# A change to a kernel

A Trainium2 kernel in raw Bass. Each change is traced through the code before it is run; then its result is given, and at the end why.

## The inputs

From the reference program:

~~~python
D_MODEL = 1024
BATCH = 1
SEQ = 256
DEPTH = 2
N_EVEN = (DEPTH + 1) // 2
N_ODD = DEPTH // 2
HEAD_DIM = 64
N_HEADS = D_MODEL // HEAD_DIM
N_KV_HEADS = 4
GROUP = N_HEADS // N_KV_HEADS
Q_WIDTH = N_HEADS * HEAD_DIM
KV_WIDTH = N_KV_HEADS * HEAD_DIM
QKV_WIDTH = Q_WIDTH + 2 * KV_WIDTH
WINDOW = 128
BLOCK = 128
NEG_INF = -1e30
POOL_WINDOWS = (2, 4, 8, 16)
N_POOL_GROUPS = len(POOL_WINDOWS)
POOL_GROUP_DIM = D_MODEL // N_POOL_GROUPS
D_FF = 2816
N_EXPERTS = 8
TOP_K = 2
D_FF_EXPERT = 3584
RMS_EPS = 1e-5
kernel_name = "hybrid_swa_sink_alibi_pool_moe_trunk"
_drawn_inputs = setup_inputs
def setup_inputs(seed: int = 0) -> dict:
    key = jax.random.key(seed)
    ks = jax.random.split(key, 24)
    f32 = jnp.float32
    nrm = lambda k, shape, scale: jax.random.normal(k, shape, f32) * scale
    gain = lambda k, shape: 1.0 + 0.05 * jax.random.normal(k, shape, f32)
    return {
        "x": jax.random.normal(ks[0], (BATCH, SEQ, D_MODEL), f32),
        "attn_norm": gain(ks[1], (N_EVEN, D_MODEL)),
        "attn_w_qkv": nrm(ks[2], (N_EVEN, D_MODEL, QKV_WIDTH), D_MODEL ** -0.5),
        "attn_sinks": nrm(ks[3], (N_EVEN, N_HEADS), 0.5),
        "attn_w_o": nrm(ks[4], (N_EVEN, Q_WIDTH, D_MODEL), Q_WIDTH ** -0.5),
        "ffn_norm": gain(ks[5], (N_EVEN, D_MODEL)),
        "ffn_w_gate": nrm(ks[6], (N_EVEN, D_MODEL, D_FF), D_MODEL ** -0.5),
        "ffn_w_up": nrm(ks[7], (N_EVEN, D_MODEL, D_FF), D_MODEL ** -0.5),
        "ffn_w_down": nrm(ks[8], (N_EVEN, D_FF, D_MODEL), D_FF ** -0.5),
        "pool_norm": gain(ks[9], (N_ODD, D_MODEL)),
        "pool_w": nrm(ks[10], (N_ODD, N_POOL_GROUPS, POOL_GROUP_DIM, POOL_GROUP_DIM), POOL_GROUP_DIM ** -0.5),
        "pool_scale": gain(ks[11], (N_ODD, D_MODEL)),
        "moe_norm": gain(ks[12], (N_ODD, D_MODEL)),
        "moe_w_router": nrm(ks[13], (N_ODD, D_MODEL, N_EXPERTS), D_MODEL ** -0.5),
        "moe_w_gate": nrm(ks[14], (N_ODD, N_EXPERTS, D_MODEL, D_FF_EXPERT), D_MODEL ** -0.5),
        "moe_w_up": nrm(ks[15], (N_ODD, N_EXPERTS, D_MODEL, D_FF_EXPERT), D_MODEL ** -0.5),
        "moe_w_down": nrm(ks[16], (N_ODD, N_EXPERTS, D_FF_EXPERT, D_MODEL), D_FF_EXPERT ** -0.5),
        "final_norm": gain(ks[17], (D_MODEL,)),
    }
def setup_inputs(seed=0):
    import zlib
    import numpy as np
    out = dict(_drawn_inputs(seed))
    spreads = {}
    factors = {}
    for name, (base, spread) in spreads.items():
        noise = np.random.default_rng([zlib.crc32(name.encode()), seed]).standard_normal(out[name].shape)
        drawn = base * np.exp(spread * noise) if base else spread * noise
        out[name] = __import__('jax').numpy.asarray(drawn.astype(out[name].dtype))
    for name, factor in factors.items():
        out[name] = (out[name] * factor).astype(out[name].dtype)
    return out
~~~

## The kernel

This version passes the check below. Parts that the changes do not touch are left out, as marked.

~~~python
from contextlib import ExitStack
import concourse.bass as bass
from concourse import mybir
F32 = mybir.dt.float32
I32 = mybir.dt.int32
U32 = mybir.dt.uint32
ALU = mybir.AluOpType
ACT = mybir.ActivationFunctionType
AX_X = mybir.AxisListType.X
P = 128
BANK = 512
D, S, T = 1024, 256, 2
KD = D // P
# ... lines 14 to 16 left out
NE, FE = 8, 3584
# ... lines 18 to 23 left out
FFN_TILES = (6, 6, 5, 5)
NFT = sum(FFN_TILES)
FH = FE // 2
FJ = FH // 4
NI = FH // P
ID = NI // 2
BASE, EXT = 64, 32
CAP = BASE + EXT
ROUNDS = -(-S // CAP)
NIT = ROUNDS * NE
# ... lines 34 to 38 left out
assert NFT * P == F0 and PER_IT % SLOTS == 0 and ID * D == SLOT and KD * 2 * FJ == SLOT
# ... lines 40 to 46 left out
class Steps:
    def __init__(self, eng, sem):
        self.eng, self.sem, self.n, self.loop = eng, sem, 0, 0
    def step(self, ins):
        ins.then_inc(self.sem, 1)
        self.n += 1
    def wait(self):
        self.eng.wait_ge(self.sem, self.n + self.loop)
    def link(self, ins):
        self.step(ins)
        self.wait()
def trunk_kernel(nc, x, norm_gains, attn_w_qkv, attn_sinks, attn_w_o, ffn_w_gate, ffn_w_up,
                 ffn_w_down, pool_w, pool_scale, moe_w_router, moe_w_gate,
                 moe_w_up, moe_w_down, final_norm, out):
    with ExitStack() as ctx:
        def sb(name, shape, dt=F32):
            return ctx.enter_context(nc.sbuf_tensor(name, shape, dt))
        def sem(name):
            return ctx.enter_context(nc.semaphore(name))
        bank = [ctx.enter_context(nc.psum_tensor(f"bank{i}", [P, BANK], F32)) for i in range(8)]
# ... lines 67 to 76 stand in the diff
        iota_f = sb("iota_f", [P, CAP])
        slot_id = sb("slot_id", [P, 2 * P])
        eps_t = sb("eps_t", [P, 1])
        warm = sb("warm", [P, 1])
        ssq = sb("ssq", [P, T])
        std = sb("std", [P, T])
        rstd = sb("rstd", [P, T])
        def part(t, at, *shape):
            n = 1
            for d in shape:
                n *= d
            v = t[:, at:at + n]
            if len(shape) == 2:
                v = v.rearrange("p (a b) -> p a b", a=shape[0])
            elif len(shape) == 3:
                v = v.rearrange("p (a b c) -> p a b c", a=shape[0], b=shape[1])
            elif len(shape) == 4:
                v = v.rearrange("p (a b c d) -> p a b c d", a=shape[0], b=shape[1], c=shape[2])
            return v
        prob = [part(ring[4], 2048 * u, 2, 4, 2 * P) for u in range(2)]
        pT = part(ring[4], 4096, 2, 2, 4, P)
        kT = part(ring[4], 6144, 2, S)
        vv = part(ring[4], 6656, T, KVW)
        hT = part(ring[5], 0, KD, S)
        qT = part(ring[5], 2048, 8, S)
        oT = part(ring[5], 4096, 8, S)
        dist = part(ring[5], 6144, 2 * P)
        iota_w = part(ring[5], 6400, 2 * P)
        iota_i = part(ring[5], 6656, 2 * P).bitcast(I32)
        aT = part(arena, 0, NFT, S)
        silu0 = part(arena, 5632, 2, S)
        band = part(arena, 6144, 4, S + P)
# ... lines 109 to 127 stand in the diff
        esink = sb("esink", [P, 2, 8])
        rden = sb("rden", [P, 2, 8])
        lg = sb("lg", [P, T, NE])
        top = sb("top", [P, T, 8])
        topi = sb("topi", [P, T, 8], U32)
        gate2 = sb("gate2", [P, T, 4])
        pick = sb("pick", [P, T, 2, NE])
        mask = sb("mask", [P, T, NE])
        comb = sb("comb", [P, T, NIT + 1])
        slot = sb("slot", [P, T, NIT + 1])
        cnt = sb("cnt", [P, NE])
        key = sb("key", [P, NE])
        ranked = sb("ranked", [P, NE])
        order = sb("order", [P, NE], U32)
        OVER, COL = NIT + 2, NIT + 3
        flagf = sb("flagf", [P, COL + NIT + 1])
        flags = sb("flags", [P, COL + NIT + 1], I32)
# ... lines 145 to 148 left out
        final_in = sem("final_in")
        full = [sem(f"full{i}") for i in range(SLOTS)]
        pool_step = sem("pool_step")
# ... lines 152 to 157 stand in the diff
        dist_ready = sem("dist_ready")
        zeros_ready = sem("zeros_ready")
        pw_scaled = sem("pw_scaled")
        egate_ready = sem("egate_ready")
        disp_part = sem("disp_part")
# ... lines 163 to 183 left out
        down0_done = sem("down0_done")
        pooled = sem("pooled")
# ... lines 186 to 196 left out
        disp_ready = sem("disp_ready")
        dispw_ready = sem("dispw_ready")
        gather_done = sem("gather_done")
        xg_ready = sem("xg_ready")
# ... lines 201 to 211 left out
        hidx_ready = sem("hidx_ready")
# ... lines 213 to 220 left out
        y_ready = sem("y_ready")
        yx_ready = sem("yx_ready")
        ctr_done = sem("ctr_done")
        sc_ready = sem("sc_ready")
        scat_done = sem("scat_done")
        xadd_done = sem("xadd_done")
# ... lines 227 to 267 left out
        def _(sp):
# ... lines 269 to 318 left out
            with sp.If(over > 0):
                for r in range(1, ROUNDS):
                    with sp.Fori(0, NE, 1) as i:
                        load_expert(i + r * NE, sp.value_load(flags[0:1, bass.ds(i + COL, 1)],
                                                              min_val=0, max_val=NE - 1))
                sp.wait_ge(gate_done, 4 * NIT)
                sp.wait_ge(gatex_done, 4 * NIT)
            with sp.Else():
# ... lines 327 to 335 left out
        def _(pool):
            own = Steps(pool, pool_step)
            def select(t, pattern, base, mult, op, fill):
                own.link(nc.gpsimd.affine_select(out=t, in_=t, compare_op=op, fill=fill, base=base,
                                                 pattern=pattern, channel_multiplier=mult))
            own.step(nc.gpsimd.memset(eps_t[:, :], EPS))
            own.link(nc.gpsimd.memset(ident[:, :], 0.0))
            nc.gpsimd.affine_select(out=ident[:, :], in_=ident[:, :], compare_op=ALU.not_equal, fill=1.0,
                                    base=0, pattern=[[-1, P]], channel_multiplier=1).then_inc(ident_ready, 1)
            pool.wait_ge(ident_ready, 1)
            own.link(nc.gpsimd.iota(iota_i, pattern=[[-1, 2 * P]], base=P, channel_multiplier=1))
            own.link(nc.gpsimd.tensor_copy(dist[:, :], iota_i))
# ... lines 348 to 356 stand in the diff
            for b in (0, P + BASE):
                own.link(nc.gpsimd.tensor_copy(slot_id[:, b:b + BASE], iota_f[:, 0:BASE]))
            for b in range(BASE, P + BASE, EXT):
                own.link(nc.gpsimd.tensor_copy(slot_id[:, b:b + EXT], iota_f[:, BASE:CAP]))
            own.link(nc.gpsimd.memset(flagf[:, :], 0.0))
            nc.gpsimd.memset(flagf[:, COL + NIT:COL + NIT + 1], float(NIT)).then_inc(const_ready, 1)
            pool.wait_ge(band_counts, 1)
            for g, w in enumerate(WINDOWS):
                b0 = band[:, g, 0:S]
                b1 = band[:, g, S:S + P]
                for b, n in ((b0, S), (b1, P)):
                    select(b, [[1, n]], 0, -1, ALU.is_ge, 0.0)
# ... lines 369 to 381 stand in the diff
            own = Steps(act, act_step)
            def preload(func):
                own.wait()
                own.step(nc.scalar.activation(warm[:, :], eps_t[:, :], func))
            act.wait_ge(ident_ready, 1)
            own.step(nc.scalar.activation(warm[:, :], eps_t[:, :], ACT.Sqrt))
            def norm(q, t):
# ... lines 389 to 392 left out
                own.link(nc.scalar.activation(nrm[:, t, :], xres[:, t, :], ACT.Square,
# ... lines 394 to 406 left out
            def exps(u, n):
                act.wait_ge(negm_ready, u + 1)
                w0 = P if n == 0 else 0
                for h in range(8):
                    pr = prob[u % 2][:, h // 4, h % 4, w0:]
                    own.step(nc.scalar.activation(pr, pr, ACT.Exp, bias=negm[:, u % 2, h:h + 1],
# ... lines 413 to 459 left out
            def flag(at):
                one = flags[0:1, at:at + 1] if isinstance(at, int) else flags[0:1, bass.ds(at, 1)]
                return act.value_load(one, min_val=0, max_val=1)
            def expert(it):
                ext = flag(it + 1)
                for j in range(4):
                    act.wait_ge(gate_done, 4 * it + j + 1)
                    if j >= 2:
                        act.wait_ge(hid_ready, 4 * it + j - 1)
                    nc.scalar.activation(sil[:, j % 2, :], bank[2 * (j % 2)][:, 0:FJ],
# ... lines 470 to 481 stand in the diff
                                             ACT.Copy).then_inc(oddu_ready, 1)
                    with act.Else():
                        act.sem_inc(oddg_ready, 1)
                        act.sem_inc(silx_ready, 1)
                        act.sem_inc(oddu_ready, 1)
                for b in (0, 2):
                    act.wait_ge(htr_done, 4 * it + b + 1)
                    i, n = 4 * b, min(4, NI - 4 * b)
                    nc.scalar.activation(hg[:, i:i + n, :],
                                         bank[HTR_BANK[b]][:, 0:n * P].rearrange("p (i s) -> p i s", i=n),
                                         ACT.Copy).then_inc(hgA_ready, 1)
                with act.If(ext > 0):
                    act.wait_ge(hxtr_done, 2 * it + 1)
                    nc.scalar.activation(hgx[:, 0:7, :],
                                         bank[6][:, 0:7 * 64].rearrange("p (i s) -> p i s", i=7),
                                         ACT.Copy).then_inc(hgxA_ready, 1)
                with act.Else():
                    act.sem_inc(hgxA_ready, 1)
                act.wait_ge(ctr_done, it + 2)
                nc.scalar.activation(sc[:, :, :], bank[4][:, :].rearrange("p (a q) -> p a q", a=4),
                                     ACT.Copy).then_inc(sc_ready, 1)
                act.wait_ge(down_done, 4 * it + 4)
                nc.scalar.activation(y[0:64, 0, :], bank[2][0:64, :], ACT.Copy).then_inc(y_ready, 1)
            for it in range(NE):
                expert(it)
            over = act.value_load(flags[0:1, OVER:OVER + 1], min_val=0, max_val=1)
            with act.If(over > 0):
                with act.Fori(NE, NIT, 1) as it:
                    expert(it)
            with act.Else():
                pass
            preload(ACT.Sqrt)
            for t in range(T):
                norm(4, t)
                act.wait_ge(rstd_ready, t + 1)
                nc.scalar.activation(out_rows(t)[:, BANK:D], out_rows(t)[:, BANK:D], ACT.Copy,
                                     scale=rstd[:, t:t + 1]).then_inc(out_ready, 1)
        @block.vector
        def _(dve):
# ... lines 521 to 526 left out
            def gained(dst, src, gi, n):
                g = gains[:, gi:gi + n].rearrange("p (k o) -> p k o", o=1)
                return nc.vector.tensor_tensor(dst, src, g.broadcast_to([P, n, dst.shape[2]]), ALU.mult)
# ... lines 530 to 536 left out
            def add_x(t, banks, wait, value):
                dve.wait_ge(wait, value)
                for h in range(2):
                    xs = xres[:, t, h * BANK:h * BANK + BANK]
                    ins = nc.vector.tensor_tensor(xs, bank[banks + 2 * t + h][:, :], xs, ALU.add)
                    if h == 0:
                        own.step(ins)
                    else:
                        own.wait()
                        ins.then_inc(x_ready, 1)
# ... lines 547 to 556 left out
            gained(router[:, :, :], router[:, :, :], 3 * KD, KD).then_inc(router_ready, 1)
# ... lines 558 to 562 left out
            own.wait()
            nc.vector.reciprocal(band[:, :, 0:S], band[:, :, 0:S]).then_inc(band_counts, 1)
            dve.wait_ge(dist_ready, 1)
            def scores(u, m, n):
# ... lines 567 to 571 left out
                for h in range(8):
                    slope = 2.0 ** (-8.0 * (8 * m + h + 1) / NH)
                    ins = nc.vector.scalar_tensor_tensor(
# ... lines 575 to 579 left out
                    else:
                        ins.then_inc(s_read, 1)
                own.wait()
# ... lines 583 to 615 left out
            own.wait()
            dve.sem_inc(pw_scaled, 1)
            def keep_poolT(t):
                for kh in range(2):
                    dve.wait_ge(pooled, 2 * t + kh + 1)
# ... lines 621 to 629 left out
            def add_mix(t, h):
                dve.wait_ge(mix_done if h else mixh_done, t + 1)
                xs = xres[:, t, h * BANK:h * BANK + BANK]
# ... lines 633 to 643 left out
            cols8 = iota_f[:, 0:NE].rearrange("p (t e) -> p t e", t=1).broadcast_to([P, T, NE])
            for t in range(T):
                dve.wait_ge(logits_done, t + 1)
                own.link(nc.vector.tensor_copy(lg[:, t, :], bank[4 + t][:, 0:NE]))
                own.link(nc.vector.max(top[:, t, :], lg[:, t, :]))
                own.link(nc.vector.max_index(topi[:, t, :], top[:, t, :], lg[:, t, :]))
                own.link(nc.vector.tensor_tensor(
                    pick[:, t, :, :], cols8,
                    topi[:, t, 0:2].rearrange("p (j o) -> p j o", o=1).broadcast_to([P, T, NE]), ALU.is_equal))
# ... lines 653 to 656 left out
            own.link(nc.vector.scalar_tensor_tensor(
                out=slot[:, :, 0:NE], in0=bank[0][:, 0:T * NE].rearrange("p (t e) -> p t e", t=T),
                scalar=1000.0, in1=mask[:, :, :], op0=ALU.add, op1=ALU.mult))
            own.link(nc.vector.tensor_scalar(slot[:, :, 0:NE], slot[:, :, 0:NE], -1000.0, None, ALU.add))
            def flag(at, top=1):
                one = flags[0:1, at:at + 1] if isinstance(at, int) else flags[0:1, bass.ds(at, 1)]
# ... lines 663 to 686 stand in the diff
            own.link(nc.vector.tensor_copy(cnt[:, :], bank[1][:, 0:NE]))
            own.link(nc.vector.scalar_tensor_tensor(out=key[:, :], in0=iota_f[:, 0:NE], scalar=-1.0 / 16,
                                                    in1=cnt[:, :], op0=ALU.mult, op1=ALU.add))
            own.link(nc.vector.tensor_scalar(key[:, 0:1], key[:, 0:1], 1000.0, None, ALU.add))
            own.link(nc.vector.max(ranked[:, :], key[:, :]))
            own.link(nc.vector.max_index(order[:, :], ranked[:, :], key[:, :]))
            own.link(nc.vector.tensor_scalar(ranked[:, 0:1], ranked[:, 0:1], -1000.0, None, ALU.add))
# ... lines 694 to 697 left out
            for r in range(ROUNDS):
                own.step(nc.vector.tensor_scalar(turns(flagf[:, COL + r * NE:COL + r * NE + NE]), by_rank,
                                                 float(r * NE), None, ALU.add))
                own.step(nc.vector.tensor_scalar(turns(flagf[:, 1 + r * NE:1 + r * NE + NE]), fullest,
                                                 CAP * r + BASE + 0.5, None, ALU.is_gt))
            own.link(nc.vector.reduce_max(flagf[:, OVER:OVER + 1], cnt[:, :], axis=AX_X))
# ... lines 704 to 710 stand in the diff
            own.link(nc.vector.tensor_tensor(gate2[:, :, 3], gate2[:, :, 1], gate2[:, :, 2], ALU.mult))
            for t in range(T):
                own.link(nc.vector.tensor_scalar(comb[:, t, 0:NE], pick[:, t, 0, :], gate2[:, t, 2:3],
                                                 None, ALU.mult))
                own.link(nc.vector.scalar_tensor_tensor(
                    out=comb[:, t, 0:NE], in0=pick[:, t, 1, :], scalar=gate2[:, t, 3:4],
                    in1=comb[:, t, 0:NE], op0=ALU.mult, op1=ALU.add))
            for r in range(1, ROUNDS):
                own.step(nc.vector.tensor_copy(comb[:, :, r * NE:r * NE + NE], comb[:, :, 0:NE]))
                own.step(nc.vector.tensor_scalar(slot[:, :, r * NE:r * NE + NE], slot[:, :, 0:NE],
                                                 float(CAP * r), None, ALU.subtract))
# ... lines 722 to 728 stand in the diff
                dve.wait_ge(xadd_done, 4 * it + 4)
                for t in range(T):
                    nc.vector.tensor_scalar(dispw[:, t, :], slot_id[:, :], slot[:, t, bass.ds(col, 1)],
                                            comb[:, t, bass.ds(col, 1)], ALU.is_equal,
                                            ALU.mult).then_inc(dispw_ready, 1)
                for j in range(4):
                    js = slice(j * FJ, j * FJ + FJ)
                    dve.wait_ge(up_done, 4 * it + j + 1)
                    dve.wait_ge(sil_ready, 4 * it + j + 1)
                    nc.vector.tensor_tensor(hid[:, js], bank[2 * (j % 2) + 1][:, 0:FJ], sil[:, j % 2, :],
# ... lines 739 to 764 stand in the diff
                                          bank[HTR_BANK[b]][:, 0:n * P].rearrange("p (i s) -> p i s", i=n)
                                          ).then_inc(hgV_ready, 1)
                with dve.If(ext > 0):
                    dve.wait_ge(hxtr_done, 2 * it + 2)
                    nc.vector.tensor_copy(hgx[:, 7:14, :],
                                          bank[7][:, 0:7 * 64].rearrange("p (i s) -> p i s", i=7)
                                          ).then_inc(hgxV_ready, 1)
                with dve.Else():
                    dve.sem_inc(hgxV_ready, 1)
                dve.wait_ge(down_done, 4 * it + 4)
                nc.vector.tensor_copy(y[64:128, 1, :], bank[2][64:128, :]).then_inc(y_ready, 1)
                with dve.If(ext > 0):
                    dve.wait_ge(downx_done, 4 * it + 4)
                    for h in range(2):
                        hp = slice(64 - 64 * h, 128 - 64 * h)
                        nc.vector.tensor_copy(y[hp, h, :], bank[3][hp, :]).then_inc(yx_ready, 1)
                with dve.Else():
                    dve.sem_inc(yx_ready, 2)
            def final(n, t):
                if t == 0:
                    dve.wait_ge(xadd_done, 4 * n + 4)
                scattered(n, t, (6, 0)[t])
                dve.wait_ge(xadd_done, 4 * n + 2 * t + 6)
                dve.sem_inc(x_ready, 1)
            for it in range(NE):
# ... lines 790 to 797 stand in the diff
            dve.wait_ge(x_ready, 3 * T + 1)
            dve.wait_ge(final_in, 16)
            own.step(nc.vector.tensor_tensor(out_rows(0), xres[:, 0, :], final_b, ALU.mult))
            with dve.If(over > 0):
                final(NIT, 1)
            with dve.Else():
                final(NE, 1)
            dve.wait_ge(x_ready, 3 * T + 2)
            for t in range(T):
                if t == 1:
                    own.step(nc.vector.tensor_tensor(out_rows(1), xres[:, 1, :], final_b, ALU.mult))
                dve.wait_ge(std_ready, 4 * T + t + 1)
                own.wait()
                nc.vector.reciprocal(rstd[:, t:t + 1], std[:, t:t + 1]).then_inc(rstd_ready, 1)
                dve.wait_ge(rstd_ready, t + 1)
                nc.vector.tensor_scalar(out_rows(t)[:, 0:BANK], out_rows(t)[:, 0:BANK], rstd[:, t:t + 1],
                                        None, ALU.mult).then_inc(out_ready, 1)
        @block.tensor
        def _(pe):
            mm = nc.tensor.matmul
            def chunk_landed(n):
                pe.wait_ge(full[ready_at[n][0]], ready_at[n][1])
            def transposes(q, banks, ts=range(T)):
                for t in ts:
                    pe.wait_ge(nrm_ready, T * q + t + 1)
                    for kh in range(2):
                        for k in range(4):
                            c = (4 * kh + k) * P
                            last = nc.tensor.transpose(bank[banks + 2 * t + kh][:, k * P:k * P + P],
                                                       nrm[:, t, c:c + P], ident[:, :])
# ... lines 828 to 963 left out
            for j, n in enumerate(FFN_TILES):
# ... lines 965 to 971 left out
                for t, f in order:
# ... lines 973 to 975 left out
                    if j == 3 and f == n - 1 and t == 0:
                        last.then_inc(down0_done, 1)
                last.then_inc(down0_done, 1)
                u += n
            def pool_mix(t, src):
                for kh in range(2):
# ... lines 982 to 987 left out
                    if src == t:
                        last.then_inc(pooled, 1)
# ... lines 990 to 1000 left out
            def map_groups(t, half):
                pe.wait_ge(poolT_ready, 2 * t + half + 1)
                for g in (2 * half, 2 * half + 1):
                    for k in range(2):
                        last = mm(bank[4 + 2 * t + half][:, (g % 2) * 2 * P:(g % 2 + 1) * 2 * P],
                                  poolT[:, 2 * g + k, t * P:t * P + P], w[:, 2 * g + k, :],
                                  start=k == 0, stop=k == 1)
                last.then_inc(mix_done if half else mixh_done, 1)
# ... lines 1009 to 1019 left out
            def logits(t):
                for k in range(KD):
                    if k % 4 == 0:
                        pe.wait_ge(rT_ready, 2 * t + k // 4 + 1)
                    last = mm(bank[4 + t][:, 0:NE], rT[:, k, t * P:t * P + P], router[:, k, :],
# ... lines 1025 to 1031 left out
            map_groups(1, 1)
            pe.wait_ge(router_ready, 1)
            pe.wait_ge(const_ready, 1)
            logits(0)
# ... lines 1036 to 1041 stand in the diff
            keep_busy(6)
            pe.wait_ge(mask_ready, 2)
            mm(bank[0][:, NE:2 * NE], upper[:, :], mask[:, 1, :], start=False, stop=True).then_inc(rank_done, 1)
# ... lines 1045 to 1059 stand in the diff
                        mm(bank[banks + h][:, :], sc[:, T * h + t, :], y[:, h, :],
                           start=True, stop=True).then_inc(scat_done, 1)
                with pe.Else():
                    for h in range(2):
# ... lines 1064 to 1070 stand in the diff
                    if j >= 2:
                        pe.wait_ge(hid_ready if up else sil_ready, 4 * it + j - 1)
                    elif j == 1:
# ... lines 1074 to 1083 stand in the diff
                        pe.sem_inc(upx_done if up else gatex_done, 1)
                    with pe.Else():
                        pass
                with pe.If(ext > 0):
                    for up in range(2):
                        w = ring[moe_slot(2 * j + up)][:, :].rearrange("p (k h c) -> p k h c", k=KD, h=2)
                        if j >= 1:
                            pe.wait_ge(upx_ready if up else gatex_ready, 4 * it + j)
                        elif not up:
                            pe.wait_ge(sc_ready, it + 1)
# ... lines 1094 to 1100 stand in the diff
                    pass
# ... lines 1102 to 1121 stand in the diff
                    for i in range(4 * b, min(4 * b + 4, NI)):
# ... lines 1123 to 1129 stand in the diff
                            c = (7 * b + i) * P
                            last = nc.tensor.transpose(bank[6 + b][:, i * 64:i * 64 + 64],
                                                       hidx[0:64, c:c + P], ident[0:64, 0:64])
                        last.then_inc(hxtr_done, 1)
                with pe.Else():
# ... lines 1135 to 1142 left out
                last.then_inc(ctr_done, 1)
                for d in range(4):
# ... lines 1145 to 1147 left out
                    half, i0 = d // 2, (d % 2) * ID
                    for i in range(ID):
                        for h in range(2):
                            last = mm(bank[2][64 * h:64 * h + 64, :],
                                      hg[:, i0 + i, half * BASE:half * BASE + BASE],
                                      w[:, i, h * BANK:h * BANK + BANK],
                                      start=d == 0 and i == 0, stop=d == 3 and i == ID - 1)
                    last.then_inc(down_done, 1)
                    with pe.If(ext < 1):
                        pe.sem_inc(downx_done, 1)
                    with pe.Else():
# ... lines 1159 to 1161 left out
                    with pe.If(ext > 0):
                        pe.wait_ge(hgxA_ready, it + 1)
                        pe.wait_ge(hgxV_ready, it + 1)
                        for ii in range(NI):
                            w = cols(moe_slot(c - 1 + ii // ID), ID, D)
                            for h in range(2):
                                q = 64 - 64 * h + 32 * (ii % 2)
                                last = mm(bank[3][q:q + 32, :], hgx[:, ii, half * EXT:half * EXT + EXT],
                                          w[:, ii % ID, h * BANK:h * BANK + BANK],
                                          start=half == 0 and ii < 2, stop=half == 1 and ii >= NI - 2)
                            if ii % ID == ID - 1:
                                last.then_inc(downx_done, 1)
                    with pe.Else():
                        pass
            def final(n):
                ext = pe.value_load(flags[0:1, n:n + 1], min_val=0, max_val=1)
# ... lines 1178 to 1187 stand in the diff
            for it in range(NE):
                extp, ext = ext, flag(it + 1)
# ... lines 1190 to 1197 stand in the diff
_INS = ["x", "norm_gains", "attn_w_qkv", "attn_sinks", "attn_w_o", "ffn_w_gate", "ffn_w_up",
        "ffn_w_down", "pool_w", "pool_scale", "moe_w_router", "moe_w_gate",
        "moe_w_up", "moe_w_down", "final_norm"]
_NORMS = ("attn_norm", "ffn_norm", "pool_norm", "moe_norm")
def _laid_out(inputs):
# ... lines 1203 to 1205 left out
    laid["attn_w_qkv"] = laid["attn_w_qkv"].reshape(KD, P, 3, BANK).transpose(2, 1, 0, 3)
    laid["attn_w_o"] = laid["attn_w_o"].reshape(2, 2, 4, HD, D).transpose(0, 1, 3, 2, 4).reshape(2, P, 4, D)
    at = [sum(FFN_TILES[:j]) for j in range(4)]
    for name in ("ffn_w_gate", "ffn_w_up"):
        w = laid[name].reshape(KD, P, F0).transpose(1, 0, 2)
        laid[name] = np.concatenate([w[:, :, f * P:(f + n) * P].reshape(-1) for f, n in zip(at, FFN_TILES)])
    w = laid["ffn_w_down"].reshape(NFT, P, D).transpose(1, 0, 2)
    laid["ffn_w_down"] = np.concatenate([w[:, f:f + n].reshape(-1) for f, n in zip(at, FFN_TILES)])
    laid["pool_w"] = laid["pool_w"].reshape(KD, P, 2 * P).transpose(1, 0, 2)
    for name in ("moe_w_gate", "moe_w_up"):
        w = laid[name].reshape(NE, KD, P, 2, 4, FJ).transpose(0, 4, 2, 1, 3, 5)
        laid[name] = w.reshape(NE, 4, P, SLOT)
    laid["moe_w_down"] = laid["moe_w_down"].reshape(NE, 4, ID, P, D).transpose(0, 1, 3, 2, 4).reshape(NE, 4, P, SLOT)
    return laid
def kernel(**inputs):
# ... lines 1221 to 1227 stand in the diff
        a = np.ascontiguousarray(laid[name])
        arrays[name] = a
        args.append(nc.dram_tensor(name, a.shape, mybir.dt.from_np(a.dtype), kind="ExternalInput").ap())
# ... lines 1231 to 1234 left out
~~~

## The check

Each version is built for the chip and then run in the instruction-level simulator with its race detector on. The run must end, and the outputs must be finite and agree with the reference within bounds. A version can fail by a data race, a semaphore race, a deadlock, NaN or inf, wrong values, a read of memory that it has not written, or a refusal by the build. The simulator fills memory that was never written with NaN and refuses most reads of bytes that still belong to an earlier tile.

## Change 1, to the kernel above

~~~diff
--- before.py
+++ after.py
@@ -67,10 +67,8 @@
         ring = [sb(f"ring{i}", [P, SLOT]) for i in range(SLOTS)]
         xres = sb("xres", [P, T, D])
         nrm = sb("nrm", [P, T, D])
-        arena = sb("arena", [P, 7680])
+        arena = sb("arena", [P, 8000])
         ident = sb("ident", [P, P])
-        upper = sb("upper", [P, P])
-        ones = sb("ones", [P, P])
         gains = sb("gains", [P, 4 * KD])
         sinks_b = sb("sinks_b", [P, NH])
         router = sb("router", [P, KD, NE])
@@ -109,19 +107,21 @@
         poolT = part(arena, 0, KD, S)
         rT = part(arena, 2048, KD, S)
         scale_b = part(ring[1], 4096, D)
-        xg = part(arena, 0, KD, CAP)
-        hid = part(arena, 768, FH)
-        hg = part(arena, 768, NI, P)
-        hidx = part(arena, 768 + FH, FH)
-        hgx = part(arena, 768 + FH, NI, BASE)
-        at = 768 + 2 * FH
+        upper = part(arena, 4096, P)
+        ones = part(arena, 4096 + P, P)
+        xg = part(arena, 0, KD, 2 * CAP)
+        hid = part(arena, KD * 2 * CAP, FH)
+        hg = part(arena, KD * 2 * CAP, NI, P)
+        hidx = part(arena, KD * 2 * CAP + FH, FH)
+        hgx = part(arena, KD * 2 * CAP + FH, NI, BASE)
+        at = KD * 2 * CAP + 2 * FH
         sil = part(arena, at, 2, FJ)
-        silx = part(arena, at + 2 * FJ, 2, FJ)
-        y = part(arena, at + 4 * FJ, 2, BANK)
-        sc = part(arena, at + 4 * FJ + 2 * BANK, 4, P)
-        assert at + 4 * FJ + 3 * BANK == 7680
+        silx = part(arena, at + 2 * FJ, FJ)
+        y = part(arena, at + 3 * FJ, 2, BANK)
+        sc = part(arena, at + 3 * FJ + 2 * BANK, 4, P)
+        assert at + 3 * FJ + 3 * BANK == 8000
         final_b = part(ring[4], 0, D)
-        disp = sb("disp", [P, T, CAP])
+        disp = sb("disp", [P, T, 2 * CAP])
         dispw = sb("dispw", [P, T, 2 * P])
         negm = sb("negm", [P, 2, 8])
         rsum = sb("rsum", [P, 2, 8])
@@ -152,6 +152,7 @@
         dve_step = sem("dve_step")
         act_step = sem("act_step")
         const_ready = sem("const_ready")
+        tri_ready = sem("tri_ready")
         band_counts = sem("band_counts")
         band_ready = sem("band_ready")
         ident_ready = sem("ident_ready")
@@ -348,9 +349,6 @@
             select(dist[:, :], [[-1, 2 * P]], P, 1, ALU.is_ge, FAR)
             select(dist[:, :], [[1, 2 * P]], -1, -1, ALU.is_ge, FAR)
             nc.gpsimd.memset(cnt[:, :], 0.0).then_inc(dist_ready, 1)
-            own.step(nc.gpsimd.memset(ones[:, :], 1.0))
-            own.link(nc.gpsimd.memset(upper[:, :], 1.0))
-            select(upper[:, :], [[1, P]], 0, -1, ALU.is_gt, 0.0)
             own.link(nc.gpsimd.iota(iota_i, pattern=[[1, 2 * P]], base=0, channel_multiplier=0))
             own.link(nc.gpsimd.tensor_copy(iota_w, iota_i))
             own.link(nc.gpsimd.tensor_copy(iota_f[:, :], iota_w[:, 0:CAP]))
@@ -369,13 +367,13 @@
                     select(b, [[-1, n]], w - 1, 1, ALU.is_ge, 0.0)
                     own.link(nc.gpsimd.tensor_tensor(b[:, 0:P], b[:, 0:P], ident[:, :], ALU.subtract))
             nc.gpsimd.memset(slot[:, :, NIT:NIT + 1], -1.0).then_inc(band_ready, 1)
-            pool.wait_ge(pooled, 2 * T)
-            own.step(nc.gpsimd.memset(y[:, :, :], 0.0))
-            own.step(nc.gpsimd.memset(comb[:, :, NIT:NIT + 1], 0.0))
-            own.wait()
-            nc.gpsimd.memset(sc[:, :, :], 0.0).then_inc(zeros_ready, 1)
-            pool.wait_ge(zeros_ready, 1)
-            for done, n in ((y_ready, 2), (yx_ready, 2), (sc_ready, 1), (ctr_done, 1), (xadd_done, 4)):
+            pool.wait_ge(down0_done, 5)
+            own.step(nc.gpsimd.memset(ones, 1.0))
+            own.link(nc.gpsimd.memset(upper, 1.0))
+            nc.gpsimd.affine_select(out=upper, in_=upper, compare_op=ALU.is_gt, fill=0.0, base=0,
+                                    pattern=[[1, P]], channel_multiplier=-1).then_inc(tri_ready, 1)
+            nc.gpsimd.memset(comb[:, :, NIT:NIT + 1], 0.0).then_inc(zeros_ready, 1)
+            for done, n in ((y_ready, 2), (yx_ready, 2), (sc_ready, 1), (ctr_done, 1), (scat_done, 4), (xadd_done, 8)):
                 pool.sem_inc(done, n)
         @block.scalar
         def _(act):
@@ -470,12 +468,12 @@
                                          ACT.Silu).then_inc(sil_ready, 1)
                     with act.If(ext > 0):
                         act.wait_ge(gatex_done, 4 * it + j + 1)
-                        if j >= 2:
-                            act.wait_ge(hidx_ready, 4 * it + j - 1)
-                        nc.scalar.activation(silx[0:64, j % 2, :], bank[4][64:128, 0:FJ],
+                        if j >= 1:
+                            act.wait_ge(hidx_ready, 4 * it + j)
+                        nc.scalar.activation(silx[0:64, :], bank[4][64:128, 0:FJ],
                                              ACT.Copy).then_inc(oddg_ready, 1)
                         act.wait_ge(gatex_ready, 4 * it + j + 1)
-                        nc.scalar.activation(silx[0:64, j % 2, :], silx[0:64, j % 2, :],
+                        nc.scalar.activation(silx[0:64, :], silx[0:64, :],
                                              ACT.Silu).then_inc(silx_ready, 1)
                         act.wait_ge(upx_done, 4 * it + j + 1)
                         nc.scalar.activation(hidx[0:64, j * FJ:j * FJ + FJ], bank[5][64:128, 0:FJ],
@@ -663,24 +661,30 @@
                 return dve.value_load(one, min_val=0, max_val=top)
             def column(it):
                 return flag(it + COL, NIT)
-            def dispatch(col):
+            def dispatch(col, side):
                 for t in range(T):
-                    nc.vector.tensor_scalar(disp[:, t, :], iota_f[:, 0:CAP], slot[:, t, bass.ds(col, 1)],
-                                            None, ALU.is_equal).then_inc((disp_part, disp_ready)[t], 1)
-            def keep_xg(n):
+                    nc.vector.tensor_scalar(disp[:, t, side * CAP:side * CAP + CAP], iota_f[:, 0:CAP],
+                                            slot[:, t, bass.ds(col, 1)], None,
+                                            ALU.is_equal).then_inc((disp_part, disp_ready)[t], 1)
+            def keep_xg(e, side):
                 for h in range(2):
-                    dve.wait_ge(gather_done, 2 * n + h - 1)
-                    ins = gained(xg[:, 4 * h:4 * h + 4, :],
-                                 bank[6 + h][:, 0:4 * CAP].rearrange("p (k s) -> p k s", k=4),
-                                 3 * KD + 4 * h, 4)
-                    ins.then_inc(xg_ready, 1)
+                    dve.wait_ge(gather_done, 2 * e + h + 1)
+                    gained(xg[:, 4 * h:4 * h + 4, side * CAP:side * CAP + CAP],
+                           bank[6 + h][:, 0:4 * CAP].rearrange("p (k s) -> p k s", k=4),
+                           3 * KD + 4 * h, 4).then_inc(xg_ready, 1)
+            def keep_pair(e, half):
+                for b in range(2):
+                    k = 4 * half + 2 * b
+                    dve.wait_ge(gather_done, 2 * e + 2 * half + b + 1)
+                    gained(xg[:, k:k + 2, :], bank[6 + b][:, 0:4 * CAP].rearrange("p (k s) -> p k s", k=2),
+                           3 * KD + k, 2).then_inc(xg_ready, 1)
             def scattered(n, t, banks=6):
                 for h in range(2):
                     dve.wait_ge(scat_done, 2 * (n * T + t) + h + 1)
                     hs = slice(h * BANK, h * BANK + BANK)
                     nc.vector.tensor_tensor(xres[:, t, hs], bank[banks + h][:, :], xres[:, t, hs],
                                             ALU.add).then_inc(xadd_done, 1)
-            dispatch(0)
+            dispatch(0, 0)
             own.link(nc.vector.tensor_tensor(gate2[:, :, 0], top[:, :, 1], top[:, :, 0], ALU.subtract))
             nc.vector.tensor_tensor(gate2[:, :, 0], gate2[:, :, 0], rstd[:, :], ALU.mult).then_inc(gap_ready, 1)
             dve.wait_ge(rank_done, 2)
@@ -704,7 +708,7 @@
             own.link(nc.vector.tensor_scalar(flagf[:, OVER:OVER + 1], flagf[:, OVER:OVER + 1],
                                              float(CAP), None, ALU.is_gt))
             nc.vector.tensor_copy(flags[:, :], flagf[:, :]).then_inc(flags_ready, 1)
-            keep_xg(1)
+            keep_xg(0, 0)
             dve.wait_ge(egate_ready, 1)
             own.link(nc.vector.tensor_scalar(gate2[:, :, 2], gate2[:, :, 1], 1.0, None, ALU.add))
             own.link(nc.vector.reciprocal(gate2[:, :, 2], gate2[:, :, 2]))
@@ -722,7 +726,7 @@
             own.wait()
             dve.wait_ge(flags_ready, 1)
             dve.wait_ge(zeros_ready, 1)
-            def expert(it):
+            def expert(it, looped=False):
                 ext = flag(it + 1)
                 dve.wait_ge(ctr_done, it + 1)
                 col = column(it)
@@ -739,26 +743,39 @@
                                             ALU.mult).then_inc(hid_ready, 1)
                     with dve.If(ext > 0):
                         dve.wait_ge(oddg_ready, 4 * it + j + 1)
-                        nc.vector.tensor_tensor(silx[0:64, j % 2, :], bank[4][0:64, 0:FJ], silx[0:64, j % 2, :],
+                        nc.vector.tensor_tensor(silx[0:64, :], bank[4][0:64, 0:FJ], silx[0:64, :],
                                                 ALU.add).then_inc(gatex_ready, 1)
                         dve.wait_ge(oddu_ready, 4 * it + j + 1)
                         nc.vector.tensor_tensor(hidx[0:64, js], bank[5][0:64, 0:FJ], hidx[0:64, js],
                                                 ALU.add).then_inc(upx_ready, 1)
                         dve.wait_ge(silx_ready, 4 * it + j + 1)
                         dve.wait_ge(upx_ready, 4 * it + j + 1)
-                        nc.vector.tensor_tensor(hidx[0:64, js], hidx[0:64, js], silx[0:64, j % 2, :],
+                        nc.vector.tensor_tensor(hidx[0:64, js], hidx[0:64, js], silx[0:64, :],
                                                 ALU.mult).then_inc(hidx_ready, 1)
                     with dve.Else():
                         dve.sem_inc(gatex_ready, 1)
                         dve.sem_inc(upx_ready, 1)
                         dve.sem_inc(hidx_ready, 1)
-                    if j < 2:
+                    if j < 2 and (looped or it > 0):
                         scattered(it, j)
-                    if j == 1:
+                    if j == 1 and looped:
                         dve.wait_ge(gather_done, 2 * it + 2)
-                        dispatch(column(it + 1))
-                keep_xg(it + 2)
+                        dispatch(column(it + 1), 0)
+                    elif j == 1 and it == 0:
+                        dve.wait_ge(gather_done, 2)
+                        dispatch(column(1), 1)
+                    elif j == 1 and it % 2 and it < NE - 1:
+                        dve.wait_ge(gather_done, 2 * it + 2)
+                        dispatch(column(it + 1), 0)
+                        dispatch(column(it + 2), 1)
+                pair = not looped and it % 2 == 1 and it < NE - 1
+                if looped:
+                    keep_xg(it + 1, 0)
+                elif it == 0:
+                    keep_xg(1, 1)
                 for b in (1, 3):
+                    if pair:
+                        keep_pair(it + 1, b // 2)
                     i, n = 4 * b, min(4, NI - 4 * b)
                     dve.wait_ge(htr_done, 4 * it + b + 1)
                     nc.vector.tensor_copy(hg[:, i:i + n, :],
@@ -790,8 +807,10 @@
                 expert(it)
             over = dve.value_load(flags[0:1, OVER:OVER + 1], min_val=0, max_val=1)
             with dve.If(over > 0):
+                dispatch(column(NE), 0)
+                keep_xg(NE, 0)
                 with dve.Fori(NE, NIT, 1) as it:
-                    expert(it)
+                    expert(it, looped=True)
                 final(NIT, 0)
             with dve.Else():
                 final(NE, 0)
@@ -1036,6 +1055,7 @@
             raw_transposes(1)
             keep_busy(4)
             logits(1)
+            pe.wait_ge(tri_ready, 1)
             pe.wait_ge(mask_ready, 1)
             mm(bank[0][:, 0:NE], upper[:, :], mask[:, 0, :], start=True, stop=True)
             mm(bank[0][:, NE:2 * NE], ones[:, :], mask[:, 0, :], start=True, stop=False)
@@ -1045,15 +1065,33 @@
             mm(bank[1][:, 0:NE], ones[:, :], mask[:, 0, :], start=True, stop=False)
             mm(bank[1][:, 0:NE], ones[:, :], mask[:, 1, :], start=False, stop=True).then_inc(rank_done, 1)
             keep_busy(4)
-            def gather(n):
-                pe.wait_ge(disp_ready, n)
-                pe.wait_ge(disp_part, n)
+            def gather(e, side):
+                pe.wait_ge(disp_ready, e + 1)
+                pe.wait_ge(disp_part, e + 1)
                 for k in range(KD):
                     for t in range(T):
                         last = mm(bank[6 + k // 4][:, (k % 4) * CAP:(k % 4) * CAP + CAP],
-                                  nrm[:, t, k * P:k * P + P], disp[:, t, :], start=t == 0, stop=t == 1)
+                                  nrm[:, t, k * P:k * P + P], disp[:, t, side * CAP:side * CAP + CAP],
+                                  start=t == 0, stop=t == 1)
                     if k % 4 == 3:
                         last.then_inc(gather_done, 1)
+            def gather_pair(e, half, second):
+                def tokens(n):
+                    for k in range(4 * half, 4 * half + 4):
+                        at = (k % 2) * 2 * CAP
+                        for t in range(T):
+                            last = mm(bank[6 + k % 4 // 2][:, at:at + n], nrm[:, t, k * P:k * P + P],
+                                      disp[:, t, 0:n], start=t == 0, stop=t == 1)
+                        if k % 2:
+                            last.then_inc(gather_done, 1)
+                pe.wait_ge(disp_ready, e + 2)
+                pe.wait_ge(disp_part, e + 2)
+                if half:
+                    pe.wait_ge(xg_ready, 2 * e + 2)
+                with pe.If(second > 0):
+                    tokens(2 * CAP)
+                with pe.Else():
+                    tokens(CAP + BASE)
             def scatter(ext, n, t, banks):
                 with pe.If(ext > 0):
                     for h in range(2):
@@ -1064,7 +1102,8 @@
                         hp = slice(64 * h, 64 * h + 64)
                         mm(bank[banks + h][:, :], sc[hp, T * h + t, :], y[hp, h, :],
                            start=True, stop=True).then_inc(scat_done, 1)
-            def gate_up(it, j, ext):
+            def gate_up(it, j, ext, looped):
+                side = 0 if looped else (it % 2) * CAP
                 for up in range(2):
                     c = 2 * j + up
                     pe.wait_ge(full[moe_slot(c)], moe_full(it, c))
@@ -1074,10 +1113,12 @@
                         pe.wait_ge(yx_ready if up else y_ready, 2 * it + 2)
                     w = ring[moe_slot(c)][:, :].rearrange("p (k h c) -> p k h c", k=KD, h=2)
                     for k in range(KD):
-                        if j == 0 and up == 0 and k % 4 == 0:
+                        if j == 0 and up == 0 and (looped or it < 2) and k % 4 == 0:
                             pe.wait_ge(xg_ready, 2 * it + k // 4 + 1)
+                        elif j == 0 and up == 0 and k % 2 == 0:
+                            pe.wait_ge(xg_ready, 4 * (it // 2) + k // 2 + 1)
                         for h in range(2):
-                            last = mm(bank[2 * (j % 2) + up][64 * h:64 * h + 64, 0:FJ], xg[:, k, 0:BASE],
+                            last = mm(bank[2 * (j % 2) + up][64 * h:64 * h + 64, 0:FJ], xg[:, k, side:side + BASE],
                                       w[:, k, h, :], start=k == 0, stop=k == KD - 1)
                     last.then_inc(up_done if up else gate_done, 1)
                     with pe.If(ext < 1):
@@ -1094,7 +1135,7 @@
                         for k in range(KD):
                             for h in range(2):
                                 q = 64 * (k % 2) + 32 * h
-                                last = mm(bank[4 + up][q:q + 32, 0:FJ], xg[:, k, BASE:CAP], w[:, k, h, :],
+                                last = mm(bank[4 + up][q:q + 32, 0:FJ], xg[:, k, side + BASE:side + CAP], w[:, k, h, :],
                                           start=k < 2, stop=k >= KD - 2)
                         last.then_inc(upx_done if up else gatex_done, 1)
                 with pe.Else():
@@ -1102,20 +1143,31 @@
             def flag(at):
                 one = flags[0:1, at:at + 1] if isinstance(at, int) else flags[0:1, bass.ds(at, 1)]
                 return pe.value_load(one, min_val=0, max_val=1)
-            def expert(it, extp, ext):
-                gate_up(it, 0, ext)
-                pe.wait_ge(y_ready, 2 * it + 2)
-                pe.wait_ge(yx_ready, 2 * it + 2)
-                pe.wait_ge(sc_ready, it + 1)
-                scatter(extp, it, 0, 6)
-                gate_up(it, 1, ext)
-                pe.wait_ge(xadd_done, 4 * it + 6)
-                scatter(extp, it, 1, 6)
-                gate_up(it, 2, ext)
-                gate_up(it, 3, ext)
+            def expert(it, extp, ext, looped=False):
+                gate_up(it, 0, ext, looped)
+                behind = looped or it > 0
+                if behind:
+                    pe.wait_ge(y_ready, 2 * it + 2)
+                    pe.wait_ge(yx_ready, 2 * it + 2)
+                    pe.wait_ge(sc_ready, it + 1)
+                    scatter(extp, it, 0, 6)
+                gate_up(it, 1, ext, looped)
+                if behind:
+                    pe.wait_ge(xadd_done, 4 * it + 6)
+                    scatter(extp, it, 1, 6)
+                gate_up(it, 2, ext, looped)
+                gate_up(it, 3, ext, looped)
+                pair = not looped and it % 2 == 1 and it < NE - 1
                 pe.wait_ge(xadd_done, 4 * it + 8)
-                gather(it + 2)
+                if looped:
+                    gather(it + 1, 0)
+                elif it == 0:
+                    gather(1, 1)
+                elif pair:
+                    second = flag(it + 2)
                 for b in range(4):
+                    if pair and b % 2 == 0:
+                        gather_pair(it + 1, b // 2, second)
                     pe.wait_ge(hid_ready, 4 * it + min(b + 3, 4) if b < 2 else 4 * it + 4)
                     if b >= 2:
                         pe.wait_ge(hidx_ready, 4 * it + 4)
@@ -1123,7 +1175,10 @@
                         last = nc.tensor.transpose(bank[HTR_BANK[b]][:, (i % 4) * P:(i % 4) * P + P],
                                                    hid[:, i * P:i * P + P], ident[:, :])
                     last.then_inc(htr_done, 1)
-                pe.wait_ge(xg_ready, 2 * it + 4)
+                if looped:
+                    pe.wait_ge(xg_ready, 2 * it + 4)
+                elif it < NE - 1:
+                    pe.wait_ge(xg_ready, 4 * ((it + 1) // 2) + 4)
                 with pe.If(ext > 0):
                     for b in range(2):
                         for i in range(7):
@@ -1178,10 +1233,10 @@
                 pe.wait_ge(sc_ready, n + 1)
                 pe.wait_ge(y_ready, 2 * n + 2)
                 pe.wait_ge(yx_ready, 2 * n + 2)
-                pe.wait_ge(xg_ready, 2 * n + 2)
+                pe.wait_ge(xg_ready, 2 * n + 2 if n > NE else 2 * n)
                 scatter(ext, n, 0, 6)
                 scatter(ext, n, 1, 0)
-            gather(1)
+            gather(0, 0)
             pe.wait_ge(flags_ready, 1)
             pe.wait_ge(zeros_ready, 1)
             ext = flag(0)
@@ -1190,8 +1245,9 @@
                 expert(it, extp, ext)
             over = pe.value_load(flags[0:1, OVER:OVER + 1], min_val=0, max_val=1)
             with pe.If(over > 0):
+                gather(NE, 0)
                 with pe.Fori(NE, NIT, 1) as it:
-                    expert(it, flag(it), flag(it + 1))
+                    expert(it, flag(it), flag(it + 1), looped=True)
                 final(NIT)
             with pe.Else():
                 final(NE)
@@ -1221,7 +1277,7 @@
     import numpy as np
     import concourse.bacc as bacc
     from concourse.bass_utils import run_bass_kernel_spmd
-    nc = bacc.Bacc("TRN2", target_bir_lowering=False, num_devices=1, dynamic_dma_scratch_size=1024)
+    nc = bacc.Bacc("TRN2", target_bir_lowering=False, num_devices=1, dynamic_dma_scratch_size=512)
     laid = _laid_out(inputs)
     arrays, args = {}, []
     for name in _INS:
~~~

### Trace

1. The diff, in order.
- Arena 7680 -> 8000 columns; the `upper` and `ones` tensors become arena views at 4096 and 4224.
- `xg` doubles to `2 * CAP` columns per k; `hid`, `hg`, `hidx`, `hgx`, `sil`, `silx` (one buffer instead of two), `y`, `sc` move; `disp` doubles.
- New semaphore `tri_ready`.
- Pool builds the triangle after `down0_done >= 5`, drops the memsets of `y` and `sc`, and adds 4 to `scat_done` and 8 to `xadd_done`.
- ACT and DVE use the single `silx`.
- DVE: `dispatch(col, side)`, `keep_xg(e, side)`, `keep_pair`; expert 0 has no `scattered`.
- PE: `gather(e, side)`, `gather_pair`, new `xg_ready` counts, no scatter in expert 0, a new overflow prologue.
- DMA scratch 1024 -> 512.

2. Layout. CAP=96, FH=1792, FJ=448. `xg` 0..1536, `hid`/`hg` 1536..3328, `hidx`/`hgx` 3328..5120, `sil` 5120..6016, `silx` 6016..6464, `y` 6464..7488, `sc` 7488..8000. The assert gives 5120+1344+1536 = 8000, so it holds.

3. Space. Arena +1280 B, two tensors -1024 B, `disp` +768 B, scratch -512 B: net +512 B. With six rings (final index 5 is seen) the visible tensors add up as: rings 172032, `xres`+`nrm` 16384, arena 32000, `disp`+`dispw` 3584, the rest about 4016, total about 228016 B, plus 512 scratch = 228528 of 229376. Rounding small tensors up to 32 B adds about 200 B. About 640 B remain; lines 145 to 148 are left out, so the total is not fully closed.

4. `ones` and `upper` at 4096..4352 lie in `aT` (0..5632). Could a down-projection matmul still read there? `down0_done` gets one per j (4) plus one at `j == 3 and f == n - 1 and t == 0`, so 5 means every down matmul completed. `poolT` and `rT` end at 4096. `own.link` on the `upper` memset waits for both memsets, then the select raises `tri_ready`, and PE waits for it before the rank matmuls. An earlier reader in left-out code, such as `keep_busy`, cannot be seen. Later writers of those bytes are `hidx` writes, behind `gatex_done`/`upx_done`; the Trainium skill's TensorE page states that matmuls complete in program order, so the rank reads are over.

5. Other aliases. `xg` 768..1536 now covers `poolT`, whose last reader is `map_groups(1, 1)`, issued before `gather(0, 0)`; `keep_xg` waits on `gather_done`. `silx`, `y`, `sc` cover `band`; all their writes follow expert matmuls, after `pool_mix`.

6. Removed zeros. Are `y` or `sc` read unwritten? Expert 0 has no scatter. From expert 1, the extended scatter reads all of `y`: ACT writes [0:64, 0], DVE [64:128, 1], and the `yx` copies the other two quarters. The short scatter reads only the first two. `sc` is written whole from bank 4. No unwritten read.

7. Pool's increments. Pool no longer waits on its last memset, but `comb` readers wait `zeros_ready`. `scat_done` +4 replaces expert 0's four scatters; `xadd_done` +8 replaces 4 plus 4. Can PE's first increment precede Pool's on `scat_done`? PE in expert 0 waits `xadd_done >= 8`, which only Pool can supply, after its `scat_done` increment. DVE waits `xadd_done >= 4` in expert 0, so its own increments also follow. Expert 1: `scattered(1,0)` waits 5, 6; `xadd_done` becomes 10, matching PE's `4 * it + 6`, then 12.

8. Single `silx`. ACT at j>=1 waits `hidx_ready >= 4*it + j`, the product of chunk j-1. At j=0 the previous expert's last product is covered: PE waited `hidx_ready, 4 * it + 4` at b>=2 before the next gate matmuls. DVE needs only ACT's chunk j-1 work for that product, so no cycle.

9. Experts 0 and 1. `dispatch(0,0)` makes disp counts 1; gather gives `gather_done` 1, 2; `xg_ready` 1, 2; PE waits 1, 2. In expert 0 DVE dispatches side 1 (counts 2), PE `gather(1,1)` waits 2, `gather_done` 3, 4, and `keep_xg(1,1)` waits 3, 4. Banks 6 and 7 were freed by `xg_ready` 2. PE waits `xg_ready` 4 before `hxtr`. Expert 1 waits 3, 4 and uses side 96.

10. Pair in expert 1 (e=2). DVE waits `gather_done` 4 and dispatches twice: disp counts 4, PE waits e+2=4. Half 0 writes banks 6 and 7 in two 192-column groups ending at 384 <= 512; `gather_done` 5, 6. `keep_pair` waits 5, 6 and raises `xg_ready` 5, 6. Half 1 waits 6, gives 7, 8, kept as 7, 8. PE then waits 8. DVE order is keep, copy b=1, keep, copy b=3; PE order is half 0, b=0, 1, half 1, b=2, 3. No cycle. Overwriting both sides of `xg` is behind expert 1's matmuls.

11. Middle and last. e=4: disp 6, gathers 9..12, `xg_ready` 10 then 12. e=6: disp 8, 13..16. Expert 2 waits 5..8, expert 6 waits 13..16; the wait before `hxtr` at it=6 is 4*3+4=16. `final(8)` waits 16. `final` on DVE waits `xadd_done` 36 = 8+28 and `scat_done` 33 after 32.

12. Is `second = flag(it + 2)` the right flag? Expert i's flag is `flag(i + 1)`, so in expert 1 this is expert 2's flag, while side 1 of the pair is expert 3. If expert 3 alone were extended, its columns 160..192 would be stale. Flags come from `fullest` by rank, the first rank being expert 0's (`key[:, 0:1]` gets 1000 added) and the other seven in descending count, placed through `turns`, which is left out. In straight descending order, or in any order formed by plain rearrangement of eight ranks (evens 0..3, odds 4..7, for example), the first of each pair is at least as full as the second. Then a set second flag implies a set first flag, and the branch is only wider than needed. A reversing `turns` would break this; nothing printed shows one.

13. Narrow branch. `keep_pair` still reads columns 160..192. The banks held 512-column scatter results from the same expert, so the bytes are written and finite, and the unextended expert never reads them.

14. Overflow. `dispatch(column(NE), 0)` gives 9; `gather(8,0)` waits 9, gives 17, 18; the loop waits 17, 18. `final(24)` waits 50 = 2*24+2. The Python tests on `it` are short-circuited by `looped`, so no register is compared.

15. Operands: `gained` gets [P, 2, 192] on both sides; Pool touches only SBUF; `silx[0:64, :]` is 2-D. All legal.

16. Weighing. Counts, aliases and bank reuse close. What remains open is the flag index, harmless if the first of a pair is the fuller, and the slim space margin. The riskiest new access is the triangle inside `aT`, closed by `pool.wait_ge(down0_done, 5)` and `pe.wait_ge(tri_ready, 1)`. The forecast is a pass; wrong values through the flag would be the next likeliest.

Verdict before the run: it passes the check (chance of passing: 77 in 100).

### Result

The version deadlocked.

~~~text
DeadlockException: Deadlock detected!
simulate(): machine quiescent with 22 timeline(s) still parked — deadlock:
  Core 0: PE waits for DVE, DVE waits for PE.
  The program has branches, so an instruction said to be still to come may never run.
  Core 0: PE is stuck at I-4867 (Matmult, kernel.py:1121): xg_ready (Sem162) is 2 and must be >= 4. DVE I-2380 (TensorTensor, kernel.py:527) would add 1, but comes 55 instructions after I-2290, where DVE is stuck; 17 more instructions would add to it.
  Core 0: DVE is stuck at I-2290 (EventSemaphore, just before kernel.py:742): up_done (Sem164) is 0 and must be >= 1. PE I-4892 (Matmult, kernel.py:1121) would add 1, but comes 22 instructions after I-4867, where PE is stuck; 35 more instructions would add to it.
  Core 0: SP is stuck at I-104 (EventSemaphore, just before kernel.py:284): gate_done (Sem163) is 0 and must be >= 1. PE I-4870 (Matmult, kernel.py:1121) would add 1, but comes 3 instructions after I-4867, where PE is stuck; 35 more instructions would add to it
~~~

## Trying a fix

PE stands at a gate matmul with `xg_ready` 2, needing 4. That is expert 0. The test for experts 0 and 1 carries `k % 4 == 0`, so at k=2 and k=6 it fails and control falls into the added `elif`. There `4 * (it // 2) + k // 2 + 1` gives 2 and then 4. Only `keep_xg(0, 0)` has run; counts 3 and 4 come from `keep_xg(1, 1)`, after DVE's wait for `up_done` 1, which needs PE to pass this matmul. SP's `gate_done` wait is a consequence; the message lists three of 22 timelines. The looped experts slip alike: iteration 8 would ask for 20 where 18 exist. The pair counts must be confined to unlooped experts from 2 on, while the first branch keeps its waits. Guarding the `elif` mends both places.

~~~diff
--- before.py
+++ after.py
@@ -1116,5 +1116,5 @@
                         if j == 0 and up == 0 and (looped or it < 2) and k % 4 == 0:
                             pe.wait_ge(xg_ready, 2 * it + k // 4 + 1)
-                        elif j == 0 and up == 0 and k % 2 == 0:
+                        elif j == 0 and up == 0 and not looped and it >= 2 and k % 2 == 0:
                             pe.wait_ge(xg_ready, 4 * (it // 2) + k // 2 + 1)
                         for h in range(2):
~~~

Experts 0 and 1 now wait for 1, 2 and 3, 4; the paired experts keep 5 to 8, 9 to 12 and 13 to 16; the loop starts at 17, 18. Each count is raised before its wait without needing PE to go further. No space or semaphore total changes. A hidden second fault is possible in the first pair, where `second = flag(it + 2)` is safe only if the left-out `turns` puts the fuller expert first, which is likely. Chance of passing: 86 in 100.

The patched version passed the check.

The run confirms that the cycle is gone, and the patch cures it with no added order and nothing given up; the patched version was not run on a chip. The run does not show whether the loop's half of the guard was reached. The forecast's "in the first pair" is too narrow: `second = flag(it + 2)` serves all three pairs, and its "likely" guesses at left-out `turns`. `flag(it + 3)` would remove that dependence.

## Why change 1 failed

The rule is ordinary Python: an `elif` is tried whenever the whole condition of the `if` above it is false, so a narrowing term sends its rejected cases onward. Before the change the test on `k % 4 == 0` had no `elif` after it, and a k that failed it simply waited for nothing.

A chip would be harmed: the program itself holds an unsatisfiable wait, which the Trainium skill's page on debugging hangs names as a cause of hangs. `keep_xg(1, 1)` stands after DVE's four-chunk loop, and that loop needs the matmuls behind PE's wait.

The trace in hindsight. Step 9 went wrong: "`xg_ready` 1, 2; PE waits 1, 2". It evaluated the `if` formula only at k=0 and k=4 and assumed that k=2 and k=6 wait for nothing. Evaluating both conditions for k=0, 2, 4, 6 at it=0 would have shown the wait for 4. Its waits "3, 4" for expert 1 also omit 2 at k=2 and 4 at k=6, which are harmless there.

Step 14's "the loop waits 17, 18" is false for the same reason: at k=2 and k=6 the `elif` had no test of `looped`. No run showed that second stall by itself, and the patched version removes it too. Step 14's remark that the tests on `it` are short-circuited by `looped` holds for the patched version as well. Step 16's closing of the counts falls with both. Step 4 names only `hidx` as the later writer over `ones` and `upper`; `hgx` runs to column 4224 and also covers `upper`, but its writes follow `hxtr_done`, so the step's conclusion stands. Step 3's open space question is settled by the build, which produced a program.

To carry over. When a narrowing test such as `k % 4 == 0` shares an `if` with the mode test and an `elif` follows, evaluate both conditions for every index in each mode, and compare each wait value with the increments that can arrive without the waiting engine going past that wait.
